# A change to a kernel

A Trainium2 kernel in Tile. Each change is traced through the code before it is run; then its result is given, and at the end why.

## The inputs

From the reference program:

~~~python
D_MODEL = 1024
BATCH = 1
SEQ = 256
DEPTH = 4
N_MIXERS = 3
N_A = (DEPTH + 2) // 3
N_B = (DEPTH + 1) // 3
N_C = DEPTH // 3
D_RNN = 1280
A_HEADS = 16
A_HEAD_DIM = D_RNN // A_HEADS
A_CONV = 4
LRU_C = 8.0
D_SGU = D_MODEL
SGU_CHUNK = 128
SGU_GROUPS = 8
SGU_GROUP_DIM = D_SGU // SGU_GROUPS
D_CONV = D_MODEL
C_CONV = 3
D_FF = 4 * D_MODEL
EPS = 1e-6
kernel_name = "hybrid_rglru_sgu_shortconv_trunk"
_drawn_inputs = setup_inputs
def setup_inputs(seed: int = 0) -> dict:
    key = jax.random.key(seed)
    ks = jax.random.split(key, 24)
    f32 = jnp.float32
    def w(k, shape, fan_in):
        return jax.random.normal(k, shape, f32) * (fan_in ** -0.5)
    def gain(k, shape):
        return 1.0 + 0.1 * jax.random.normal(k, shape, f32)
    def bias(k, shape, scale=0.1):
        return scale * jax.random.normal(k, shape, f32)
    a_c = jax.random.uniform(ks[11], (N_A, D_RNN), f32, minval=0.9, maxval=0.999)
    a0 = a_c ** (1.0 / LRU_C)
    a_lambda = jnp.log(a0) - jnp.log1p(-a0)
    return {
        "x": jax.random.normal(ks[0], (BATCH, SEQ, D_MODEL), f32),
        "norm_mix_g": gain(ks[1], (DEPTH, D_MODEL)),
        "norm_mlp_g": gain(ks[2], (DEPTH, D_MODEL)),
        "final_norm_g": gain(ks[3], (D_MODEL,)),
        "a_w_in": w(ks[4], (N_A, D_MODEL, 2 * D_RNN), D_MODEL),
        "a_conv_w": w(ks[5], (N_A, A_CONV, D_RNN), A_CONV),
        "a_conv_b": bias(ks[6], (N_A, D_RNN)),
        "a_gate_a_w": w(ks[7], (N_A, A_HEADS, A_HEAD_DIM, A_HEAD_DIM), A_HEAD_DIM),
        "a_gate_a_b": bias(ks[8], (N_A, D_RNN)),
        "a_gate_x_w": w(ks[9], (N_A, A_HEADS, A_HEAD_DIM, A_HEAD_DIM), A_HEAD_DIM),
        "a_gate_x_b": bias(ks[10], (N_A, D_RNN)),
        "a_lambda": a_lambda,
        "a_w_out": w(ks[12], (N_A, D_RNN, D_MODEL), D_RNN),
        "b_w_in": w(ks[13], (N_B, D_MODEL, 2 * D_SGU), D_MODEL),
        "b_norm_g": gain(ks[14], (N_B, D_SGU)),
        "b_w_s": w(ks[15], (N_B, SGU_GROUPS, SGU_CHUNK, SGU_CHUNK), SGU_CHUNK),
        "b_s_bias": gain(ks[16], (N_B, SGU_GROUPS, SGU_CHUNK)),
        "b_w_out": w(ks[17], (N_B, D_SGU, D_MODEL), D_SGU),
        "c_w_in": w(ks[18], (N_C, D_MODEL, 3 * D_CONV), D_MODEL),
        "c_conv_w": w(ks[19], (N_C, C_CONV, D_CONV), C_CONV),
        "c_w_out": w(ks[20], (N_C, D_CONV, D_MODEL), D_CONV),
        "mlp_w1": w(ks[21], (DEPTH, D_MODEL, D_FF), D_MODEL),
        "mlp_w2": w(ks[22], (DEPTH, D_FF, D_MODEL), D_FF),
    }
def setup_inputs(seed=0):
    import zlib
    import numpy as np
    out = dict(_drawn_inputs(seed))
    spreads = {}
    factors = {'a_gate_a_b': 4.762}
    for name, (base, spread) in spreads.items():
        noise = np.random.default_rng([zlib.crc32(name.encode()), seed]).standard_normal(out[name].shape)
        drawn = base * np.exp(spread * noise) if base else spread * noise
        out[name] = __import__('jax').numpy.asarray(drawn.astype(out[name].dtype))
    for name, factor in factors.items():
        out[name] = (out[name] * factor).astype(out[name].dtype)
    return out
~~~

## The kernel

This version passes the check below.

~~~python
from contextlib import ExitStack
import numpy as np
import concourse.bass as bass
import concourse.tile as tile
from concourse import mybir
from concourse._compat import with_exitstack
F32 = mybir.dt.float32
F32R = mybir.dt.float32r
I32 = mybir.dt.int32
AF = mybir.ActivationFunctionType
ALU = mybir.AluOpType
P = 128
T = 256
D = 1024
KD = D // P
DEPTH = 4
D_RNN = 1280
KR = D_RNN // P
HEAD = 80
GRP = 5
D_FF = 4096
NF = D_FF // 512
CHUNK = 2048
EPS = 1e-6
RSQRT_SEED = 0x5F3759DF - (1 << 22)
LRU_C = 8.0
HI_AT, LO_AT, MOVING_AT = 0, 128, 960
KINDS = "abca"
AHEAD = 4
SOON = 100
LATER = 150
N_WIDE = 20
SBUF_FROM, SMALL = 16512, 9600
HALF = P // 2
LRU_ORDER = (
    ("branch", 4), ("branch", 2), ("branch", 4), ("gated", 4), ("gates", 0), ("recur", (0, 1)), ("gates", 1),
    ("recur", (2, 3, 4)), ("gated", 2), ("gated", 4),
)
def _const_columns():
    at, col = {}, 0
    for name, n in (
        ("mix_g", DEPTH * KD), ("mlp_g", DEPTH * KD), ("final_g", KD),
        ("a_conv_w", 2 * 4 * KR), ("a_conv_b", 2 * KR), ("a_ba", 2 * KR), ("a_bx", 2 * KR),
        ("a_lam", 2 * KR), ("b_g", KD), ("c_conv_w", 3 * KD),
    ):
        at[name] = col
        col += n
    return at, col
CONST_AT, CONST_N = _const_columns()
@with_exitstack
def trunk(ctx: ExitStack, tc: tile.TileContext, xT, consts, sbias, weights, out, widths, whole, causal):
    nc = tc.nc
    MULT, ADD, SUB, MAX = ALU.mult, ALU.add, ALU.subtract, ALU.max
    ctx.enter_context(tc.manual_schedule(engines={mybir.EngineType.PE}))
    const = ctx.enter_context(tc.tile_pool(name="const", bufs=1))
    xpool = ctx.enter_context(tc.tile_pool(name="xpool", bufs=1))
    work = ctx.enter_context(tc.tile_pool(name="work", bufs=1))
    taken = SBUF_FROM + 4 * (CONST_N + 3 * P + 8 * KR + D // P * T) + SMALL
    def pool(name, n_bytes, at=None, bufs=1):
        nonlocal taken
        gap = 0 if at is None else (at - taken) % 1024
        if gap:
            ctx.enter_context(tc.tile_pool(name=f"before_{name}", bufs=1)).tile([P, gap // 4], F32, name=f"gap_{name}")
        taken += gap + n_bytes
        return ctx.enter_context(tc.tile_pool(name=name, bufs=bufs))
    xspool = pool("xspool", KD * 2 * T * 4, MOVING_AT)
    wide = pool("wide", N_WIDE * 2 * T * 4, MOVING_AT)
    rawp = pool("rawp", 12 * 4096, 0, bufs=12)
    hip = pool("hip", (AHEAD + 1) * CHUNK * 4, HI_AT, bufs=AHEAD + 1)
    lop = pool("lop", (AHEAD + 1) * CHUNK * 4, LO_AT, bufs=AHEAD + 1)
    psum = ctx.enter_context(tc.tile_pool(name="psum", bufs=8, space=bass.MemoryType.PSUM))
    def wtile(dtype=F32, name="wk"):
        return wide.tile([P, 2, T], dtype, name=name, tag="wk", bufs=N_WIDE)
    def bank():
        return psum.tile([P, 512], F32, name="ps", tag="ps")
    n_chunks = len(widths)
    ready = {}
    asked = [0]
    def fetch(i, step=1024):
        n = widths[i]
        if i in whole:
            raw = rawp.tile([P, 1024], F32, name="raw", tag="raw")
            nc.sync.dma_start(out=raw[:, :n], in_=weights[i, :, :n])
            if i in masked:
                masked[i](raw)
            ready[i] = raw
            return []
        hi = hip.tile([P, CHUNK], F32R, name="whi", tag="whi")
        lo = lop.tile([P, CHUNK], F32R, name="wlo", tag="wlo")
        ready[i] = (hi, lo)
        steps = []
        for c0 in range(0, n, 1024):
            c1 = min(c0 + 1024, n)
            raw = rawp.tile([P, 1024], F32, name="raw", tag="raw")
            for c in range(c0, c1, step):
                steps.append((raw, slice(c - c0, min(c + step, c1) - c0), slice(c, min(c + step, c1))))
        def load(raw, e, s):
            nc.sync.dma_start(out=raw[:, e], in_=weights[i, :, s])
        def part(raw, e, s):
            nc.scalar.copy(out=hi[:, s], in_=raw[:, e])
            nc.vector.tensor_tensor(out=lo[:, s], in0=raw[:, e], in1=hi.bitcast(F32)[:, s], op=SUB)
        return [(lambda a=a: load(*a), lambda a=a: part(*a)) for a in steps]
    masked = {}
    used = [0]
    def next_chunk():
        i = used[0]
        used[0] += 1
        while asked[0] < n_chunks:
            ahead = sum(n not in whole for n in range(i + 1, asked[0]))
            if asked[0] > i and ahead + (asked[0] not in whole) > AHEAD:
                break
            with tc.high_priority(offset=-LATER):
                for load, part in fetch(asked[0]):
                    load()
                    part()
            asked[0] += 1
        return ready.pop(i)
    def chunk(nk, nw):
        assert widths[used[0]] == nk * nw
        return [t[:, :nk * nw].rearrange("p (k w) -> p k w", w=nw) for t in next_chunk()]
    def mm3(ps, w_hi, w_lo, x_hi, x_lo, start, stop):
        for n, (a, b) in enumerate(((w_hi, x_hi), (w_hi, x_lo), (w_lo, x_hi))):
            nc.tensor.matmul(ps, a, b, start=start and n == 0, stop=stop and n == 2,
                             skip_group_check=True)
    cst = const.tile([P, CONST_N], F32, name="cst")
    ones = const.tile([P, P], F32, name="ones")
    nc.vector.memset(ones, 1.0)
    ones_r = const.tile([P, P], F32R, name="ones_r")
    nc.scalar.copy(out=ones_r, in_=ones)
    eye = const.tile([P, P], F32, name="eye")
    nc.gpsimd.affine_select(out=eye, in_=ones, pattern=[[1, P]], compare_op=ALU.is_equal, fill=0.0, base=0,
                            channel_multiplier=-1)
    def col(name, i):
        c = CONST_AT[name] + i
        return cst[:, c:c + 1]
    def xpair(i):
        return xpool.tile([P, 2, T], F32, name=f"x{i}", tag=f"x{i}")
    xs_now = [None] * KD
    sq_now = [None]
    x_res = [xpair(i) for i in range(KD // 2)]
    def prep(k, g_name, g_at):
        x, g = x_res[k // 2][:, k % 2, :], col(g_name, g_at + k)
        xs = xspool.tile([P, 2 * T], F32R, name=f"xs{k}", tag=f"xs{k}")
        hi, lo = slice(0, T), slice(T, 2 * T)
        nc.scalar.activation(xs[:, hi], x, AF.Copy, scale=g)
        nc.vector.scalar_tensor_tensor(out=xs[:, lo], in0=x, scalar=g, in1=xs.bitcast(F32)[:, hi], op0=MULT, op1=SUB)
        xs_now[k] = (xs[:, hi], xs[:, lo])
    def warm(fn, src):
        t = work.tile([P, 1], F32, name="warm", tag="warm")
        nc.scalar.activation(t, src[:, :1], fn)
    def sumsq(i):
        sq = wtile(name="sq")
        nc.scalar.activation(sq, x_res[i], AF.Square)
        add_squares(i, sq)
    def add_squares(i, sq):
        if i == 0:
            sq_now[0] = work.tile([P, T], F32, name="sum", tag="sum", bufs=2)
            nc.vector.tensor_tensor(out=sq_now[0], in0=sq[:, 0, :], in1=sq[:, 1, :], op=ADD)
        else:
            for j in range(2):
                nc.vector.tensor_tensor(out=sq_now[0], in0=sq_now[0], in1=sq[:, j, :], op=ADD)
    def rsqrt(ss, table=False):
        v, y, t = (work.tile([P, 2], F32, name="rc", tag="rc", bufs=12) for _ in range(3))
        if table:
            nc.vector.tensor_scalar(out=v, in0=ss, scalar1=1.0 / D, scalar2=EPS, op0=MULT, op1=ADD)
            nc.scalar.activation(t, v, AF.Sqrt)
            nc.vector.reciprocal(out=y, in_=t)
            nc.vector.scalar_tensor_tensor(out=t, in0=y, scalar=-0.5, in1=y, op0=MULT, op1=MULT)
            nc.vector.tensor_tensor(out=t, in0=t, in1=v, op=MULT)
            nc.vector.scalar_tensor_tensor(out=y, in0=t, scalar=1.5, in1=y, op0=ADD, op1=MULT)
            return y
        nc.scalar.activation(v, ss, AF.Copy, scale=0.5 / D, bias=0.5 * EPS)
        nc.gpsimd.tensor_scalar(out=y.bitcast(I32), in0=v.bitcast(I32), scalar1=-0.5, scalar2=float(RSQRT_SEED),
                                op0=MULT, op1=ADD)
        for _ in range(3):
            nc.gpsimd.tensor_tensor(out=t, in0=y, in1=y, op=MULT)
            nc.gpsimd.tensor_tensor(out=t, in0=t, in1=v, op=MULT)
            nc.gpsimd.tensor_scalar(out=t, in0=t, scalar1=-1.0, scalar2=1.5, op0=MULT, op1=ADD)
            nc.gpsimd.tensor_tensor(out=y, in0=y, in1=t, op=MULT)
        return y
    class Scales:
        def first(self, table=False):
            ps = bank()
            for c in range(2):
                nc.tensor.matmul(ps[:, 2 * c:2 * c + 2], sq_now[0][:, c * P:(c + 1) * P], ones[:, :2],
                                 start=True, stop=True)
            with tc.high_priority(offset=SOON):
                self.col = rsqrt(ps[:, 0:4].rearrange("p (c two) -> p c two", two=2)[:, :, 0], table)
                eng = nc.vector if table else nc.gpsimd
                hi, lo = (work.tile([P, 2], F32R, name="rc2", tag="rc2", bufs=4) for _ in range(2))
                eng.tensor_copy(out=hi, in_=self.col)
                eng.tensor_tensor(out=lo, in0=self.col, in1=hi.bitcast(F32), op=SUB)
                self.diag = []
                for part in (hi, lo):
                    diag = work.tile([P, 2, P], F32R, name="diag", tag="diag", bufs=4)
                    for c in range(2):
                        nc.vector.tensor_scalar_mul(diag[:, c, :], eye, part.bitcast(F32)[:, c:c + 1])
                    self.diag.append(diag.rearrange("p c t -> p (c t)"))
        def second(self, copy=True):
            ps = bank()
            for n, diag in enumerate(self.diag):
                nc.tensor.matmul(ps[:, :T], ones_r, diag, start=n == 0, stop=n == 1)
            if not copy:
                return ps[:, :T]
            self.row = work.tile([P, T], F32, name="rs", tag="rs", bufs=2)
            nc.scalar.copy(out=self.row, in_=ps[:, :T])
    def both(r):
        return r.unsqueeze(1).broadcast_to([P, 2, T])
    def in_mm(nm, hooks={}):
        banks = [bank() for _ in range((nm + 1) // 2)]
        parts = [(0, KD)] if nm == 2 else [(0, KD // 2), (KD // 2, KD)]
        for k0, k1 in parts:
            w_hi, w_lo = chunk(k1 - k0, nm * P)
            for k in range(k0, k1):
                for m in range(nm):
                    s = slice(m * P, (m + 1) * P)
                    o = banks[m // 2][:, (m % 2) * T:(m % 2 + 1) * T]
                    mm3(o, w_hi[:, k - k0, s], w_lo[:, k - k0, s], xs_now[k][0], xs_now[k][1],
                        start=k == 0 and m % 2 == 0, stop=k == KD - 1)
                if k in hooks:
                    hooks[k]()
        return [b.rearrange("p (j t) -> p j t", t=T) for b in banks]
    def out_mm(acc, srcs, n_done, nk_all):
        parts = [chunk(2, D) for _ in range(len(srcs) // 2)]
        last = n_done + len(srcs) == nk_all
        ks, ms = range(len(srcs)), range(KD)
        for k, m in [(k, m) for m in ms for k in ks] if last else [(k, m) for k in ks for m in ms]:
            s = slice(m * P, (m + 1) * P)
            o = acc[m // 2][:, (m % 2) * T:(m % 2 + 1) * T]
            w_hi, w_lo = parts[k // 2]
            mm3(o, w_hi[:, k % 2, s], w_lo[:, k % 2, s], srcs[k][0], srcs[k][1],
                start=n_done + k == 0 and m % 2 == 0, stop=last and k == len(srcs) - 1)
    def out_proj(srcs, n_last):
        acc = [bank() for _ in range(KD // 2)]
        n = len(srcs)
        for k in range(0, n - n_last, 2):
            out_mm(acc, srcs[k:k + 2], k, n)
        out_mm(acc, srcs[n - n_last:], n - n_last, n)
        return acc
    def add_residual(acc, g_name, g_at):
        for i in range(KD // 2):
            o = acc[i].rearrange("p (j t) -> p j t", t=T)
            if g_name is not None:
                nc.vector.tensor_tensor(out=x_res[i], in0=o, in1=x_res[i], op=ADD)
                for j in range(2):
                    prep(2 * i + j, g_name, g_at)
                sumsq(i)
            else:
                sq = wtile(name="sq")
                for j in range(2):
                    nc.vector.tensor_tensor(out=x_res[i][:, j, :], in0=o[:, j, :], in1=x_res[i][:, j, :], op=ADD)
                    nc.scalar.activation(sq[:, j, :], x_res[i][:, j, :], AF.Square)
                add_squares(i, sq)
    def split(v):
        hi, lo = wtile(F32R, "hi"), wtile(F32R, "lo")
        nc.scalar.copy(out=hi, in_=v)
        nc.vector.tensor_tensor(out=lo, in0=v, in1=hi.bitcast(F32), op=SUB)
        return hi, lo
    def tiles_of(pair):
        return [(pair[0][:, j, :], pair[1][:, j, :]) for j in range(2)]
    def mlp(nxt):
        scale = Scales()
        def hidden(banks):
            srcs = []
            for ps in banks:
                u = wtile(name="u")
                nc.vector.scalar_tensor_tensor(out=u, in0=ps, scalar=0.0, in1=both(scale.row), op0=MAX, op1=MULT)
                hi, lo, sq = wtile(F32R, "hi"), wtile(F32R, "lo"), wtile(name="hsq")
                nc.scalar.activation(hi, u, AF.Square)
                nc.scalar.activation(sq, u, AF.Square)
                nc.vector.tensor_tensor(out=lo, in0=sq, in1=hi.bitcast(F32), op=SUB)
                srcs += tiles_of((hi, lo))
            return srcs
        def second(acc, b, srcs):
            if b == NF - 1:
                out_mm(acc, srcs, 4 * b, 4 * NF)
            else:
                for h in range(2):
                    out_mm(acc, srcs[2 * h:2 * h + 2], 4 * b + 2 * h, 4 * NF)
        banks = in_mm(4, {6: scale.first})
        acc = None
        for b in range(1, NF):
            nxt_banks = in_mm(4, {3: scale.second} if b == 1 else {})
            if acc is None:
                before = hidden(banks)
                acc = [bank() for _ in range(KD // 2)]
            now = hidden(nxt_banks)
            second(acc, b - 1, before)
            before = now
        second(acc, NF - 1, before)
        add_residual(acc, *nxt)
    lam2 = const.tile([P, 2 * KR], F32, name="lam2")
    lam4 = const.tile([P, 2 * KR], F32, name="lam4")
    half_b = const.tile([P, 4 * KR], F32, name="half_b")
    def softplus_lambda():
        n = 2 * KR
        def small():
            return work.tile([P, n], F32, name="sp", tag="sp", bufs=8)
        lam = cst[:, CONST_AT["a_lam"]:CONST_AT["a_lam"] + n]
        neg, mag, t, d, s, s2, q = (small() for _ in range(7))
        nc.vector.tensor_scalar_mul(neg, lam, -1.0)
        nc.vector.tensor_tensor(out=mag, in0=lam, in1=neg, op=MAX)
        nc.scalar.activation(t, mag, AF.Exp, scale=-1.0)
        nc.vector.tensor_scalar_add(d, t, 2.0)
        nc.vector.reciprocal(out=d, in_=d)
        nc.vector.tensor_tensor(out=s, in0=t, in1=d, op=MULT)
        nc.vector.tensor_tensor(out=s2, in0=s, in1=s, op=MULT)
        nc.vector.tensor_scalar_mul(q, s2, 1.0 / 19.0)
        for i in range(17, 1, -2):
            nc.vector.scalar_tensor_tensor(out=q, in0=q, scalar=1.0 / i, in1=s2, op0=ADD, op1=MULT)
        nc.vector.scalar_tensor_tensor(out=q, in0=q, scalar=1.0, in1=s, op0=ADD, op1=MULT)
        nc.vector.tensor_scalar_max(neg, neg, 0.0)
        nc.vector.scalar_tensor_tensor(out=q, in0=q, scalar=2.0, in1=neg, op0=MULT, op1=ADD)
        nc.vector.tensor_scalar_mul(lam2, q, LRU_C / 4)
        nc.vector.tensor_scalar_mul(lam4, q, -LRU_C / 2)
        nc.vector.tensor_scalar_mul(half_b, cst[:, CONST_AT["a_ba"]:CONST_AT["a_ba"] + 4 * KR], 0.5)
    def mixer_a(layer):
        scale = Scales()
        xc = []
        beside = {}
        for g in range(KR // GRP):
            pairs = [wtile(name="be") for _ in range(2)]
            beside.update({(g, m + 1): pairs[m // 2][:, m % 2, :] for m in range(GRP - 2)})
        rg, ig = ([wtile(name=n) for _ in range(KR // 2)] for n in ("rg", "ig"))
        hs, gs, srcs = [], [], []
        def branch(banks):
            for ps in banks:
                raw = wtile(name="xr")
                nc.vector.tensor_tensor(out=raw, in0=ps, in1=both(scale.row), op=MULT)
                conv = wtile(name="xc")
                for j in range(2):
                    m = 2 * len(xc) + j
                    def tap(i):
                        return col("a_conv_w", (layer * 4 + i) * KR + m)
                    nc.scalar.activation(conv[:, j, :], raw[:, j, :], AF.Identity, scale=tap(3),
                                         bias=col("a_conv_b", layer * KR + m))
                    for i in (2, 1, 0):
                        d = 3 - i
                        nc.vector.scalar_tensor_tensor(
                            out=conv[:, j, d:], in0=raw[:, j, :T - d], scalar=tap(i), in1=conv[:, j, d:],
                            op0=MULT, op1=ADD)
                    g, i = divmod(m, GRP)
                    if (g, i - 1) in beside:
                        nc.scalar.copy(out=beside[g, i - 1][:HALF], in_=conv[:HALF, j, :])
                    if (g, i + 1) in beside:
                        nc.scalar.copy(out=beside[g, i + 1][HALF:], in_=conv[HALF:, j, :])
                xc.append(conv)
        def gates(g):
            own = [xc[(g * GRP + m) // 2][:, (g * GRP + m) % 2, :] for m in range(GRP)]
            near = [own[1]] + [beside[g, m] for m in range(1, GRP - 1)] + [own[GRP - 2]]
            at = 0
            for m in range(GRP):
                mt = g * GRP + m
                ps = bank().rearrange("p (j t) -> p j t", t=T)
                for e in range(2):
                    for n, x in enumerate((own[m], near[m])):
                        if at % 8 == 0:
                            w = next_chunk().rearrange("p (k w) -> p k w", w=P)
                        nc.tensor.matmul(ps[:, e, :], w[:, at % 8, :], x, start=n == 0, stop=n == 1)
                        at += 1
                for e, dst in enumerate((rg, ig)):
                    c = (2 * e + layer) * KR + mt
                    nc.scalar.activation(dst[mt // 2][:, mt % 2, :], ps[:, e, :], AF.Tanh, scale=0.5,
                                         bias=half_b[:, c:c + 1])
        def recur(pairs):
            th, qs = {}, {}
            for i in pairs:
                th[i], qs[i] = wtile(name="th"), wtile(name="q")
                for dst, fn, lam in ((th[i], AF.Tanh, lam2), (qs[i], AF.Exp, lam4)):
                    for j in range(2):
                        c = layer * KR + 2 * i + j
                        nc.scalar.activation(dst[:, j, :], rg[i][:, j, :], fn, scale=lam[:, c:c + 1],
                                             bias=lam[:, c:c + 1])
                nc.vector.tensor_scalar_add(qs[i], qs[i], 1.0)
                t = rg[i]
                nc.vector.scalar_tensor_tensor(out=t, in0=th[i], scalar=1.0, in1=qs[i], op0=ADD, op1=MULT)
                nc.vector.scalar_tensor_tensor(out=qs[i], in0=t, scalar=4.0, in1=qs[i], op0=SUB, op1=MULT)
                nc.vector.scalar_tensor_tensor(out=ig[i], in0=ig[i], scalar=1.0, in1=xc[i], op0=ADD, op1=MULT)
            for i in pairs:
                nc.scalar.activation(th[i], th[i], AF.Sqrt)
                nc.vector.scalar_tensor_tensor(out=th[i], in0=qs[i], scalar=-0.25, in1=th[i], op0=MULT, op1=MULT)
                nc.vector.tensor_tensor(out=ig[i], in0=ig[i], in1=th[i], op=MULT)
                nc.vector.tensor_scalar(out=qs[i], in0=qs[i], scalar1=-0.5, scalar2=-1.0, op0=MULT, op1=ADD)
                h = xc[i]
                for j in range(2):
                    nc.vector.tensor_tensor_scan(out=h[:, j, :], data0=qs[i][:, j, :], data1=ig[i][:, j, :],
                                                 initial=0.0, op0=MULT, op1=ADD)
                hs.append(h)
        def gated(nm):
            for ps in in_mm(nm):
                gate = wtile(name="gate")
                nc.vector.tensor_tensor(out=gate, in0=ps, in1=both(scale.row), op=MULT)
                nc.scalar.activation(gate, gate, AF.Gelu_apprx_tanh)
                gs.append(gate)
                meet()
        def meet():
            while 2 * min(len(hs), len(gs)) > len(srcs):
                i = len(srcs) // 2
                nc.vector.tensor_tensor(out=hs[i], in0=hs[i], in1=gs[i], op=MULT)
                srcs.extend(tiles_of(split(hs[i])))
        hooks = [{7: scale.first}, {}, {0: scale.second}] if layer == 0 else [{6: scale.first}, {6: scale.second}, {}]
        banks = []
        for n, (what, arg) in enumerate(LRU_ORDER):
            if what == "branch":
                banks += in_mm(arg, hooks[n])
                if hasattr(scale, "row"):
                    branch(banks)
                    banks = []
            elif what == "gates":
                gates(arg)
            elif what == "recur":
                with tc.high_priority(offset=SOON):
                    recur(arg)
                meet()
            else:
                gated(arg)
        return out_proj(srcs, 2)
    def mixer_b(layer):
        scale = Scales()
        s_bias = [wtile(name="sb").rearrange("p j t -> p (j t)") for _ in range(2)]
        for h in range(2):
            nc.sync.dma_start(out=s_bias[h], in_=sbias[:, h * 512:(h + 1) * 512].broadcast_to([P, 512]))
        def flat(dtype=F32, name="v"):
            return wtile(dtype, name).rearrange("p j t -> p (j t)")
        v = [[flat() for _ in range(2)] for _ in range(2)]
        ss = work.tile([P, 4], F32, name="ss", tag="ss")
        for h in range(2):
            ps = [bank() for _ in range(2)]
            for kc in range(2):
                w_hi, w_lo = chunk(KD // 2, 512)
                for k in range(KD // 2):
                    for c in range(2):
                        kk = kc * KD // 2 + k
                        xs = xs_now[kk]
                        s = slice(c * P, (c + 1) * P)
                        for n, (a, b) in enumerate(((0, w_hi), (0, w_lo), (1, w_hi))):
                            nc.tensor.matmul(ps[c], xs[a][:, s], b[:, k, :], start=kk == 0 and n == 0,
                                             stop=kk == KD - 1 and n == 2)
                        if (h, kk, c) == (0, 5, 1):
                            scale.first()
                        if (h, kk, c) == (1, 2, 1):
                            scale.second()
            for c in range(2):
                vv = v[c][h]
                junk = flat(name="junk")
                nc.scalar.activation(vv, ps[c], AF.Gelu_apprx_tanh, scale=scale.col[:, c:c + 1])
                nc.scalar.activation(junk, vv, AF.Square, accum_out=ss[:, 2 * c + h:2 * c + h + 1])
        ssv = ss.rearrange("p (c h) -> p c h", h=2)
        sst = work.tile([P, 2], F32, name="sst", tag="sst")
        nc.vector.tensor_tensor(out=sst, in0=ssv[:, :, 0], in1=ssv[:, :, 1], op=ADD)
        rv = rsqrt(sst)
        for c in range(2):
            for h in range(2):
                nc.scalar.activation(v[c][h], v[c][h], AF.Copy, scale=rv[:, c:c + 1])
        u, y = [], []
        def channels(hooks={}):
            for ps in in_mm(4, hooks):
                t = wtile(name="ub")
                nc.vector.tensor_tensor(out=t, in0=ps, in1=both(scale.row), op=MULT)
                nc.scalar.activation(t, t, AF.Gelu_apprx_tanh)
                u.append(t)
        def mix():
            w = next_chunk().rearrange("p (g t) -> p g t", t=P)
            for i in range(KD // 2):
                ps = bank().rearrange("p (j c t) -> p j c t", j=2, c=2)
                t = wtile(name="y")
                cols = [slice(g % 4 * P, (g % 4 + 1) * P) for g in (2 * i, 2 * i + 1)]
                for j in range(2):
                    for c in range(2):
                        nc.tensor.matmul(ps[:, j, c, :], v[c][i // 2][:, cols[j]], w[:, 2 * i + j, :],
                                         start=True, stop=True)
                for j in range(2):
                    nc.vector.scalar_tensor_tensor(
                        out=t[:, j, :].rearrange("p (c t) -> p c t", c=2), in0=ps[:, j],
                        scalar=col("b_g", layer * KD + 2 * i + j),
                        in1=s_bias[i // 2][:, cols[j]].unsqueeze(1).broadcast_to([P, 2, P]), op0=MULT, op1=ADD)
                y.append(t)
                if i < 2:
                    finish(i)
        srcs = []
        def finish(i):
            nc.vector.tensor_tensor(out=y[i], in0=y[i], in1=u[i], op=MULT)
            srcs.extend(tiles_of(split(y[i])))
        channels()
        channels({KD // 2 - 1: mix})
        for i in range(2, KD // 2):
            finish(i)
        return out_proj(srcs, 4)
    def mixer_c(layer):
        scale = Scales()
        conv = []
        for b in range(2):
            gc = []
            g_banks = in_mm(4, {} if b else {6: scale.first})
            x_banks = in_mm(4, {} if b else {3: scale.second})
            for ps in g_banks:
                t = wtile(name="gc")
                nc.vector.tensor_tensor(out=t, in0=ps, in1=both(scale.row), op=MULT)
                gc.append(t)
            for i, ps in enumerate(x_banks):
                xv = wtile(name="xv")
                nc.vector.tensor_tensor(out=xv, in0=ps, in1=both(scale.row), op=MULT)
                nc.vector.tensor_tensor(out=xv, in0=xv, in1=gc[i], op=MULT)
                y = wtile(name="cv")
                for j in range(2):
                    m = 4 * b + 2 * i + j
                    def tap(n):
                        return col("c_conv_w", (layer * 3 + n) * KD + m)
                    nc.scalar.activation(y[:, j, :], xv[:, j, :], AF.Copy, scale=tap(2))
                    for n in (1, 0):
                        d = 2 - n
                        nc.vector.scalar_tensor_tensor(
                            out=y[:, j, d:], in0=xv[:, j, :T - d], scalar=tap(n), in1=y[:, j, d:],
                            op0=MULT, op1=ADD)
                conv.append(y)
        srcs = []
        for b in range(2):
            for i, ps in enumerate(in_mm(4)):
                y = conv[2 * b + i]
                gb = wtile(name="gb")
                nc.vector.tensor_tensor(out=gb, in0=ps, in1=both(scale.row), op=MULT)
                nc.vector.tensor_tensor(out=y, in0=y, in1=gb, op=MULT)
                srcs += tiles_of(split(y))
        return out_proj(srcs, 4)
    def lower(raw):
        nc.gpsimd.affine_select(out=raw[:, :D], in_=raw[:, :D], pattern=[[0, KD], [1, P]],
                                compare_op=ALU.is_ge, fill=0.0, base=0, channel_multiplier=-1)
    for i in causal:
        masked[i] = lower
    def load_x(k):
        nc.sync.dma_start(out=x_res[k // 2][:, k % 2, :], in_=xT[k])
    warm(AF.Exp, ones)
    load_x(0)
    nc.sync.dma_start(out=cst, in_=consts)
    steps = []
    for i in range(2):
        for load, part in fetch(i, step=512):
            if len(steps) < KD:
                load()
                load_x(len(steps) + 1) if len(steps) + 1 < KD else None
            steps.append(part)
    asked[0] = 2
    softplus_lambda()
    for k in range(KD):
        prep(k, "mix_g", 0)
        steps[k]()
    for i in range(KD // 2):
        sumsq(i)
    counts = {"a": 0, "b": 0, "c": 0}
    for i, kind in enumerate(KINDS):
        acc = {"a": mixer_a, "b": mixer_b, "c": mixer_c}[kind](counts[kind])
        counts[kind] += 1
        add_residual(acc, "mlp_g", i * KD)
        if i + 1 == DEPTH:
            warm(AF.Sqrt, sq_now[0])
        mlp(("mix_g", (i + 1) * KD) if i + 1 < DEPTH else (None, 0))
    scale = Scales()
    scale.first(table=True)
    xg = []
    for i in range(KD // 2):
        t = wtile(name="xg")
        for j in range(2):
            nc.scalar.activation(t[:, j, :], x_res[i][:, j, :], AF.Copy, scale=col("final_g", 2 * i + j))
        xg.append(t)
    row = scale.second(copy=False)
    for i in range(KD // 2):
        o = wtile(name="o")
        for j in range(2):
            nc.vector.tensor_tensor(out=o[:, j, :], in0=xg[i][:, j, :], in1=row, op=MULT)
            if i == 0:
                (nc.sync if j else nc.scalar).dma_start(out=out[j], in_=o[:, j, :])
        if i:
            (nc.sync if i % 2 else nc.scalar).dma_start(out=out[2 * i:2 * i + 2].rearrange("k p t -> p k t"), in_=o)
    assert used[0] == n_chunks
def _in_chunks(w, c0, c1):
    out = []
    while c0 < c1:
        n = min(512, c1 - c0)
        step = CHUNK // n
        for k in range(0, KD, step):
            part = w[k * P:(k + step) * P, c0:c0 + n]
            out.append(part.reshape(step, P, n).transpose(1, 0, 2).reshape(P, step * n))
        c0 += n
    return out
def _out_chunks(w):
    return [w[k:k + 2 * P].reshape(2, P, D).transpose(1, 0, 2).reshape(P, 2 * D) for k in range(0, w.shape[0], 2 * P)]
def _band_chunks(gates, g):
    cols = []
    fulls = []
    for w in gates:
        full = np.zeros((GRP * P, GRP * P), w.dtype)
        for h in range(GRP * P // HEAD):
            s = slice(h * HEAD, (h + 1) * HEAD)
            full[s, s] = w[g * GRP * P // HEAD + h]
        fulls.append(full)
    for m in range(GRP):
        for full in fulls:
            to = full[:, m * P:(m + 1) * P]
            beside = np.zeros((P, P), full.dtype)
            if m + 1 < GRP:
                beside[:HALF] = to[(m + 1) * P:(m + 1) * P + HALF]
            if m:
                beside[HALF:] = to[m * P - HALF:m * P]
            cols += [to[m * P:(m + 1) * P], beside]
    return [np.concatenate(cols[i:i + 8], axis=1) for i in range(0, len(cols), 8)]
def _weight_chunks(p):
    out, whole, causal = [], [], []
    def unsplit(chunks):
        whole.extend(range(len(out), len(out) + len(chunks)))
        return chunks
    counts = {"a": 0, "b": 0, "c": 0}
    for i, kind in enumerate(KINDS):
        j = counts[kind]
        counts[kind] += 1
        if kind == "a":
            w = p["a_w_in"][j]
            at = {"gated": 0, "branch": D_RNN}
            for what, arg in LRU_ORDER:
                if what == "gates":
                    out += unsplit(_band_chunks((p["a_gate_a_w"][j], p["a_gate_x_w"][j]), arg))
                elif what != "recur":
                    out += _in_chunks(w, at[what], at[what] + arg * P)
                    at[what] += arg * P
            out += _out_chunks(p["a_w_out"][j])
        elif kind == "b":
            w = p["b_w_in"][j]
            out += _in_chunks(w, D, 2 * D) + _in_chunks(w, 0, D)
            causal.append(len(out) - 1)
            out += unsplit([p["b_w_s"][j].transpose(2, 0, 1).reshape(P, D)])
            out[-2:] = out[:-3:-1]
            whole[-1] -= 1
            out += _out_chunks(p["b_w_out"][j])
        else:
            w = p["c_w_in"][j]
            for b in range(2):
                out += _in_chunks(w, D + 512 * b, D + 512 * b + 512)
                out += _in_chunks(w, 2 * D + 512 * b, 2 * D + 512 * b + 512)
            out += _in_chunks(w, 0, D)
            out += _out_chunks(p["c_w_out"][j])
        w1, w2 = p["mlp_w1"][i], p["mlp_w2"][i]
        first = [_in_chunks(w1, b * 512, b * 512 + 512) for b in range(NF)]
        second = [_out_chunks(w2[b * 512:b * 512 + 512]) for b in range(NF)]
        out += first[0]
        for b in range(1, NF):
            out += first[b] + second[b - 1]
        out += second[NF - 1]
    return out, whole, causal
def kernel(**inputs):
    import concourse.bacc as bacc
    from concourse.bass_utils import run_bass_kernel_spmd
    p = {k: np.asarray(v) for k, v in inputs.items()}
    chunks, whole, causal = _weight_chunks(p)
    widths = [c.shape[1] for c in chunks]
    weights = np.zeros((len(chunks), P, CHUNK), np.float32)
    for i, c in enumerate(chunks):
        weights[i, :, :c.shape[1]] = c
    def tiles(a):
        return np.ascontiguousarray(a).reshape(-1, P).T
    consts = np.concatenate(
        [tiles(p[n]) for n in ("norm_mix_g", "norm_mlp_g", "final_norm_g", "a_conv_w", "a_conv_b", "a_gate_a_b",
                               "a_gate_x_b", "a_lambda", "b_norm_g", "c_conv_w")], axis=1)
    arrays = {
        "xT": np.ascontiguousarray(p["x"].reshape(T, D).T).reshape(KD, P, T),
        "consts": np.ascontiguousarray(consts),
        "sbias": np.ascontiguousarray(p["b_s_bias"].reshape(1, D)),
        "weights": weights,
    }
    nc = bacc.Bacc("TRN2", target_bir_lowering=False, num_devices=1)
    aps = [nc.dram_tensor(n, a.shape, mybir.dt.from_np(a.dtype), kind="ExternalInput").ap() for n, a in arrays.items()]
    out = nc.dram_tensor("outT", (KD, P, T), F32, kind="ExternalOutput").ap()
    with tile.TileContext(nc) as tc:
        trunk(tc, *aps, out, widths, whole, causal)
    got = run_bass_kernel_spmd(nc, [arrays], core_ids=[0]).results[0]["outT"]
    return np.ascontiguousarray(got.reshape(D, T).T).reshape(p["x"].shape)
~~~

## The check

Each version is built for the chip and then run in the instruction-level simulator with its race detector on. The run must end, and the outputs must be finite and agree with the reference within bounds. A version can fail by a data race, a semaphore race, a deadlock, NaN or inf, wrong values, a read of memory that it has not written, or a refusal by the build. The simulator fills memory that was never written with NaN and refuses most reads of bytes that still belong to an earlier tile. Tile gives a tile its slot at its first write; tiles of one tag take their slots in the order in which the code first writes them, while other ready work may be reordered; a deadlock over slots is found when the kernel is built. The race detector takes semaphore waits and drains, with what follows from them, as order. Queue order serves between TensorE's matmuls and transposes, except in the row-tile case below; on another engine it does not order a compute instruction's write after an earlier compute instruction's read, whatever the distance. It also counts as data races, when nothing orders them, two engines on one PSUM bank and 32-partition quadrant, reads included; two matmuls from different row tiles of one tiling mode into one bank and quadrant; and two Pool instructions in which different Q7 cores both read or both write the same 16 partitions, the cores being counted from each operand's start partition. A wait on an engine's compute instruction covers its earlier compute instructions. Most reads of SBUF or PSUM bytes last written under another tensor's name are refused, padding included.

## Change 1, to the kernel above

~~~diff
--- before.py
+++ after.py
@@ -194,7 +194,7 @@
                 for part in (hi, lo):
                     diag = work.tile([P, 2, P], F32R, name="diag", tag="diag", bufs=4)
                     for c in range(2):
-                        nc.vector.tensor_scalar_mul(diag[:, c, :], eye, part.bitcast(F32)[:, c:c + 1])
+                        eng.tensor_scalar_mul(diag[:, c, :], eye, part.bitcast(F32)[:, c:c + 1])
                     self.diag.append(diag.rearrange("p c t -> p (c t)"))
         def second(self, copy=True):
             ps = bank()
@@ -298,22 +298,30 @@
             return work.tile([P, n], F32, name="sp", tag="sp", bufs=8)
         lam = cst[:, CONST_AT["a_lam"]:CONST_AT["a_lam"] + n]
         neg, mag, t, d, s, s2, q = (small() for _ in range(7))
-        nc.vector.tensor_scalar_mul(neg, lam, -1.0)
-        nc.vector.tensor_tensor(out=mag, in0=lam, in1=neg, op=MAX)
+        nc.gpsimd.tensor_scalar_mul(neg, lam, -1.0)
+        nc.gpsimd.tensor_tensor(out=mag, in0=lam, in1=neg, op=MAX)
         nc.scalar.activation(t, mag, AF.Exp, scale=-1.0)
-        nc.vector.tensor_scalar_add(d, t, 2.0)
+        nc.gpsimd.tensor_scalar_add(d, t, 2.0)
         nc.vector.reciprocal(out=d, in_=d)
-        nc.vector.tensor_tensor(out=s, in0=t, in1=d, op=MULT)
-        nc.vector.tensor_tensor(out=s2, in0=s, in1=s, op=MULT)
-        nc.vector.tensor_scalar_mul(q, s2, 1.0 / 19.0)
+        nc.gpsimd.tensor_tensor(out=s, in0=t, in1=d, op=MULT)
+        nc.gpsimd.tensor_tensor(out=s2, in0=s, in1=s, op=MULT)
+        nc.gpsimd.tensor_scalar_mul(q, s2, 1.0 / 19.0)
         for i in range(17, 1, -2):
-            nc.vector.scalar_tensor_tensor(out=q, in0=q, scalar=1.0 / i, in1=s2, op0=ADD, op1=MULT)
-        nc.vector.scalar_tensor_tensor(out=q, in0=q, scalar=1.0, in1=s, op0=ADD, op1=MULT)
-        nc.vector.tensor_scalar_max(neg, neg, 0.0)
-        nc.vector.scalar_tensor_tensor(out=q, in0=q, scalar=2.0, in1=neg, op0=MULT, op1=ADD)
-        nc.vector.tensor_scalar_mul(lam2, q, LRU_C / 4)
-        nc.vector.tensor_scalar_mul(lam4, q, -LRU_C / 2)
-        nc.vector.tensor_scalar_mul(half_b, cst[:, CONST_AT["a_ba"]:CONST_AT["a_ba"] + 4 * KR], 0.5)
+            nc.gpsimd.scalar_tensor_tensor(out=q, in0=q, scalar=1.0 / i, in1=s2, op0=ADD, op1=MULT)
+        nc.gpsimd.scalar_tensor_tensor(out=q, in0=q, scalar=1.0, in1=s, op0=ADD, op1=MULT)
+        nc.gpsimd.tensor_scalar_max(neg, neg, 0.0)
+        nc.gpsimd.scalar_tensor_tensor(out=q, in0=q, scalar=2.0, in1=neg, op0=MULT, op1=ADD)
+        nc.gpsimd.tensor_scalar_mul(lam2, q, LRU_C / 4)
+        nc.gpsimd.tensor_scalar_mul(lam4, q, -LRU_C / 2)
+        nc.gpsimd.tensor_scalar_mul(half_b, cst[:, CONST_AT["a_ba"]:CONST_AT["a_ba"] + 4 * KR], 0.5)
+    last_fn = []
+    def function(*args, **kw):
+        ins = nc.scalar.activation(*args, **kw).ins
+        if last_fn:
+            tc.add_manual_dep(ins, last_fn.pop().name,
+                              mybir.DependencyInfo(mybir.DependencyClass.NoSync, mybir.DependencyReason.DATA),
+                              reason="tables")
+        last_fn.append(ins)
     def mixer_a(layer):
         scale = Scales()
         xc = []
@@ -360,8 +368,7 @@
                         at += 1
                 for e, dst in enumerate((rg, ig)):
                     c = (2 * e + layer) * KR + mt
-                    nc.scalar.activation(dst[mt // 2][:, mt % 2, :], ps[:, e, :], AF.Tanh, scale=0.5,
-                                         bias=half_b[:, c:c + 1])
+                    function(dst[mt // 2][:, mt % 2, :], ps[:, e, :], AF.Tanh, scale=0.5, bias=half_b[:, c:c + 1])
         def recur(pairs):
             th, qs = {}, {}
             for i in pairs:
@@ -369,18 +376,18 @@
                 for dst, fn, lam in ((th[i], AF.Tanh, lam2), (qs[i], AF.Exp, lam4)):
                     for j in range(2):
                         c = layer * KR + 2 * i + j
-                        nc.scalar.activation(dst[:, j, :], rg[i][:, j, :], fn, scale=lam[:, c:c + 1],
-                                             bias=lam[:, c:c + 1])
+                        function(dst[:, j, :], rg[i][:, j, :], fn, scale=lam[:, c:c + 1], bias=lam[:, c:c + 1])
                 nc.vector.tensor_scalar_add(qs[i], qs[i], 1.0)
                 t = rg[i]
                 nc.vector.scalar_tensor_tensor(out=t, in0=th[i], scalar=1.0, in1=qs[i], op0=ADD, op1=MULT)
                 nc.vector.scalar_tensor_tensor(out=qs[i], in0=t, scalar=4.0, in1=qs[i], op0=SUB, op1=MULT)
                 nc.vector.scalar_tensor_tensor(out=ig[i], in0=ig[i], scalar=1.0, in1=xc[i], op0=ADD, op1=MULT)
             for i in pairs:
-                nc.scalar.activation(th[i], th[i], AF.Sqrt)
+                function(th[i], th[i], AF.Sqrt)
+            for i in pairs:
                 nc.vector.scalar_tensor_tensor(out=th[i], in0=qs[i], scalar=-0.25, in1=th[i], op0=MULT, op1=MULT)
                 nc.vector.tensor_tensor(out=ig[i], in0=ig[i], in1=th[i], op=MULT)
-                nc.vector.tensor_scalar(out=qs[i], in0=qs[i], scalar1=-0.5, scalar2=-1.0, op0=MULT, op1=ADD)
+                nc.scalar.activation(qs[i], qs[i], AF.Copy, scale=-0.5, bias=-1.0)
                 h = xc[i]
                 for j in range(2):
                     nc.vector.tensor_tensor_scan(out=h[:, j, :], data0=qs[i][:, j, :], data1=ig[i][:, j, :],
@@ -390,7 +397,7 @@
             for ps in in_mm(nm):
                 gate = wtile(name="gate")
                 nc.vector.tensor_tensor(out=gate, in0=ps, in1=both(scale.row), op=MULT)
-                nc.scalar.activation(gate, gate, AF.Gelu_apprx_tanh)
+                function(gate, gate, AF.Gelu_apprx_tanh)
                 gs.append(gate)
                 meet()
         def meet():
~~~

### Trace

1. The diff, hunk by hunk.
   - `Scales.first`: the `diag` products (F32R [P, 2, P], tag `diag`, 4 buffers) go from `nc.vector` to `eng`, which is Pool unless `table`.
   - `softplus_lambda`: every VectorE line except `reciprocal` goes to Pool. It touches `sp` tiles [P, 20], `lam2`, `lam4`, `half_b`, `cst`.
   - New `last_fn` and `function`: each wrapped ACTIVATE gets a NoSync edge to the previous wrapped one.
   - `gates`: the Tanh out of a PSUM bank is wrapped.
   - `recur`: Tanh, Exp and Sqrt are wrapped; the second loop is split in two; the final `qs` affine goes from VectorE to ScalarE.
   - `gated`: Gelu is wrapped.

2. `diag`: is the Pool operand set legal and written? Inputs are `eye` (SBUF, from `affine_select`), and `part.bitcast(F32)[:, c:c + 1]`, a [P, 1] SBUF operand written just above by `eng.tensor_copy` and `eng.tensor_tensor`. The output is SBUF; no PSUM is involved. Pool already writes F32R in `eng.tensor_copy(out=hi, in_=self.col)`, so that output dtype is exercised on this engine. The value is 0 or 1 times an already F32R-rounded number, so nothing changes numerically. Two writes, c = 0 and c = 1, fill the tile before `second` reads the flattened [P, 256]. With `table=True`, `eng` is `nc.vector` and the line is the old one.

3. Pool's own order: `hi` is written by Pool and read by the next Pool instruction. The Trainium skill warns that consecutive Pool instructions are no barrier between Q7 cores, so a core reading partitions another core wrote could see stale bytes. Here every operand starts at partition 0 and spans 128, so core k touches 16k..16k+15 in both instructions. Tile also tracks the dependence on the tiles and emits waits as needed.

4. `softplus_lambda` in order: `neg` = -lam, `mag` = max(lam, neg) on Pool; `t` by ACT; `d` = t + 2 on Pool; `reciprocal` of `d` on VectorE in place; `s` on Pool reads that `d`; then `s2`, `q`. The crossings Pool→ACT→Pool→VectorE→Pool all go through tracked tiles, so Tile places the semaphores. The loop `range(17, 1, -2)` runs i = 17, 15, …, 3, eight trips, with `out=q, in0=q` elementwise in place at equal addresses. `tensor_scalar_max(neg, neg, 0.0)` comes after `mag` has read `neg`. Seven `sp` tiles against 8 buffers: no slot is reused.

5. Are the Pool forms accepted by the build? `tensor_scalar` and `tensor_tensor` on Pool already occur in `rsqrt`, with MULT and ADD. `scalar_tensor_tensor` and the MAX forms on Pool are new. All operands are F32 in SBUF, and no Pool operand is in PSUM. The Trainium skill does not say whether `scalar_tensor_tensor` is offered there. No printed line shows a refusal, and this is the residual risk. `half_b` reads `cst` columns `a_ba` onward, 40 columns, covering `a_ba` and `a_bx`, as before.

6. Readers of the results: `lam2`, `lam4` and `half_b` are read by ACT as scale and bias. They are written once in the text before `mixer_a` is traced, so Tile orders ACT after Pool's write.

7. `function`: which way does the edge point? It calls `tc.add_manual_dep(ins, last.name, ...)`, later first, earlier second. The documented helper adds an edge to the earlier instruction from each later one, so this argument order makes the later follow the earlier. First trip: `last_fn` is empty, no edge, append. Second trip: pop the first, edge, append. The list always holds one entry, carried from layer 0 into layer 1. `mybir` is imported, and `function` is defined before `mixer_a` uses it.

8. Could a NoSync edge replace a needed wait? Neighbours in the chain: the last Tanh of `gates(0)` writes `ig[2]`, and the next reads `rg[0]` into `th[0]`. The last Exp writes `qs[1]`, and the next is Sqrt on `th[0]`. The rg/ig pair in `gates` writes distinct tiles, and gates in `gated` are distinct tiles. No consecutive pair has a direct data dependence, so no data edge shares that pair.

9. Can the chain close a cycle with slots? It follows code order, so the question is whether code order alone fits in the 20 `wk` slots. Layer 0:
   - After the branches: `xc` 5 and `be` 4, making 9 (`xr` released).
   - `gated` 4 adds 2 gates: 11.
   - `gates(0)` adds rg0–2 and ig0–2: 17; releasing two `be` leaves 15.
   - `recur((0, 1))` adds th and q twice: at most 19.
   - Afterwards th, q, rg, ig of both pairs go: 11. `meet` splits pair 0 (+2, −2) and pair 1 likewise, peak at most 13, back to 11.
   - `gates(1)` adds rg3, ig3, rg4, ig4: 15, then 13 without the last `be`.
   - `recur((2, 3, 4))` adds 6: at most 19, and after the drops 7 are left.
   - The last gates add 1 and 2, with two split tiles each.

   The peak is at most 19 of 20. Layer 1 only runs `branch` in two portions. Execution in code order is therefore always feasible, and every chain edge and first write agrees with that order.

10. PSUM under the chain: in `gates` each bank is released by two chained Tanhs. PE is manually scheduled in code order, and each Tanh depends only on earlier code. The first branch stage of layer 0 holds 5 banks plus the two `Scales` banks, within 8. `high_priority` changes preference, not the edges, so no cycle arises.

11. The split loop: Sqrt of all `th[i]` first, then for each i `th` = -0.25·qs·th, `ig`·th, then `qs`. Sqrt reads `th[i]` after `t = (th + 1)·qs` has consumed the Tanh value, a VectorE read before an ACT write that Tile orders. Pairs share no tile, so the regrouping keeps the values.

12. The moved affine: `nc.scalar.activation(qs[i], qs[i], AF.Copy, scale=-0.5, bias=-1.0)`. Immediate scale and bias on Copy already occur in `rsqrt`. It writes `qs[i]` after VectorE reads it for `th`, and before the scan reads `data0`. Both crossings lie on one tracked tile. ×0.5 is exact, so the result equals the old one. The Copy is outside the chain but constrained by its data.

13. Table switching: `function` only orders activations; the loads are placed by the compiler, so an ACTIVATE keeps its table. Unwrapped Gelu or Square elsewhere may fall between without harm.

14. Weighing: no race, slot cycle or value change was found. The riskiest new access is ACT's in-place write of `qs[i]` between two VectorE uses, closed by Tile's tracking of that tile. The chain is closed by the peak of at most 19 slots under `N_WIDE = 20`. Remaining doubt is a build refusal of the Pool `scalar_tensor_tensor`. The forecast is that the version passes.

Verdict before the run: it passes the check (chance of passing: 77 in 100).

### Result

The version was refused by the build.

~~~text
AssertionError: tensor_tensor on nc.gpsimd: max with in0 dt.float32, in1 dt.float32 and out dt.float32 has no Pool-engine datapath: with a floating-point out the Pool engine runs only pow, or add, subtract and mult on floating-point inputs (neuron-cc: NCC_IBIR766 "the Pool engine only supports pow/add/subtract/mult for float TensorTensor", or NCC_IXCG966 / NCC_IXCG083 when in0 is a 32- or 64-bit integer); use nc.vector.tensor_tensor
  line 679, in kernel: trunk(tc, *aps, out, widths, whole, causal)
  line 550, in trunk: softplus_lambda()
  line 302, in softplus_lambda: nc.gpsimd.tensor_tensor(out=mag, in0=lam, in1=neg, op=MAX)
~~~

## Trying a fix

The build refuses `nc.gpsimd.tensor_tensor(out=mag, in0=lam, in1=neg, op=MAX)` in `softplus_lambda`: with a floating-point output, Pool's `tensor_tensor` runs only pow, or add, subtract and mult on floating-point inputs. Here `lam`, `neg` and `mag` are all F32 and the operation is max. The change set this off by moving the line from `nc.vector` to Pool. The line before it, a `tensor_scalar_mul`, was accepted. A repair has to supply the maximum on an engine that has it, and VectorE ran this very line in the passing kernel. The other printed `tensor_tensor` calls on Pool use MULT or SUB. `tensor_scalar_max(neg, neg, 0.0)` also takes a maximum, but with a scalar, a form that the message does not name, so it stays on Pool.

~~~diff
--- before.py
+++ after.py
@@ -300,5 +300,5 @@
         neg, mag, t, d, s, s2, q = (small() for _ in range(7))
         nc.gpsimd.tensor_scalar_mul(neg, lam, -1.0)
-        nc.gpsimd.tensor_tensor(out=mag, in0=lam, in1=neg, op=MAX)
+        nc.vector.tensor_tensor(out=mag, in0=lam, in1=neg, op=MAX)
         nc.scalar.activation(t, mag, AF.Exp, scale=-1.0)
         nc.gpsimd.tensor_scalar_add(d, t, 2.0)
~~~

VectorE has the maximum, so this refusal goes. `neg` now crosses from Pool to VectorE, and `tensor_scalar_max` rewrites it on Pool after that read; both dependences lie on a tracked tile, and no tile is added. The build stopped at the second line of the function, so the `scalar_tensor_tensor` lines and `tensor_scalar_max` on Pool are untested behind it. A second refusal there is the main risk, ahead of the new ScalarE chain. Chance of passing: 62 in 100.

The patched version was refused by the build.

~~~text
ValueError: I-152: Engine Pool is invalid for TensorScalarPtr instruction. Must be DVE. A scalar_tensor_tensor runs only on the Vector engine (DVE), and the compiler refuses the program. Use nc.vector.scalar_tensor_tensor
  line 679, in kernel: trunk(tc, *aps, out, widths, whole, causal)
  line 550, in trunk: softplus_lambda()
  line 310, in softplus_lambda: nc.gpsimd.scalar_tensor_tensor(out=q, in0=q, scalar=1.0 / i, in1=s2, op0=ADD, op1=MULT)
~~~

### A second try, on top of the first

The first fault is gone: the build passes the `mag` line, and a second refusal that it hid now shows. The message says that a `scalar_tensor_tensor` runs only on the Vector engine, and it names the line in `for i in range(17, 1, -2)`, reached on its first trip, i = 17. The change moved this instruction to Pool in three lines: the loop's, the one with `scalar=1.0, in1=s`, and the one with `scalar=2.0, in1=neg`. The last two would be refused in turn. This repair puts all three back on `nc.vector`; every other printed `scalar_tensor_tensor` is there already. The `tensor_scalar` forms are another call, which `rsqrt` already makes on Pool, and the run got past `tensor_scalar_mul` and `tensor_scalar_add` there. They stay, as does `tensor_scalar_max`, not yet reached.

~~~diff
--- before.py
+++ after.py
@@ -308,8 +308,8 @@
         nc.gpsimd.tensor_scalar_mul(q, s2, 1.0 / 19.0)
         for i in range(17, 1, -2):
-            nc.gpsimd.scalar_tensor_tensor(out=q, in0=q, scalar=1.0 / i, in1=s2, op0=ADD, op1=MULT)
-        nc.gpsimd.scalar_tensor_tensor(out=q, in0=q, scalar=1.0, in1=s, op0=ADD, op1=MULT)
+            nc.vector.scalar_tensor_tensor(out=q, in0=q, scalar=1.0 / i, in1=s2, op0=ADD, op1=MULT)
+        nc.vector.scalar_tensor_tensor(out=q, in0=q, scalar=1.0, in1=s, op0=ADD, op1=MULT)
         nc.gpsimd.tensor_scalar_max(neg, neg, 0.0)
-        nc.gpsimd.scalar_tensor_tensor(out=q, in0=q, scalar=2.0, in1=neg, op0=MULT, op1=ADD)
+        nc.vector.scalar_tensor_tensor(out=q, in0=q, scalar=2.0, in1=neg, op0=MULT, op1=ADD)
         nc.gpsimd.tensor_scalar_mul(lam2, q, LRU_C / 4)
         nc.gpsimd.tensor_scalar_mul(lam4, q, -LRU_C / 2)
~~~

No `scalar_tensor_tensor` is left on Pool, so this refusal cannot recur. `q`, `s`, `s2` and `neg` cross between Pool and VectorE on tracked tiles; the seven `sp` tiles still fit 8 buffers. Untested are `tensor_scalar_max` on Pool, the `diag` products there with a [P, 1] scalar, and the `function` edges. Code order needs at most 19 of 20 wide slots, so a pass is more likely than not. Chance of passing: 80 in 100.

The patched version passed the check.

The run confirms that the build accepts the whole version, `tensor_scalar_max` and the `diag` products on Pool included; it was not run on a chip. The patch cures both refusals and gives up only Pool placement of `mag` and three `scalar_tensor_tensor` lines. The first forecast's "The build stopped at the second line of the function" is inexact: it stopped at the second instruction there. No run tested the `function` edges alone.

## Why change 1 failed

The operation, not only its operands, decides which engine may run an instruction. By the first message, a float `tensor_tensor` on Pool is limited to pow, add, subtract and mult. By the second, `scalar_tensor_tensor` belongs to VectorE whatever its operations are. Before the change, all four of these lines stood on `nc.vector`, which protected them from both rules.

On a chip. The build refuses this version, so no program exists and nothing reaches a chip.

The trace in hindsight. Step 5 went wrong. It noted that "`scalar_tensor_tensor` and the MAX forms on Pool are new" and then weighed them by operand memory and dtype. The passing kernel's Pool `tensor_tensor` lines use only MULT and SUB, so `op=MAX` had no precedent there. Step 14 then narrowed the remaining doubt to `scalar_tensor_tensor`, dropping the MAX line that is traced earlier.

That remaining doubt was well placed: the second run refused `scalar_tensor_tensor` on Pool. Of the two MAX forms only the `tensor_tensor` was at fault, for the patched version keeps `tensor_scalar_max` on Pool and passes. It also keeps the `diag` products, the chain of `function` and the ScalarE Copy.

To carry over. When instructions move from VectorE to Pool, check each instruction form and op code as well as operand memory and dtype: a float `tensor_tensor` there is limited to pow, add, subtract and mult, so `op=MAX` is refused, and `scalar_tensor_tensor` is refused whatever its ops.
